# Two-stream modulated transformer layers followed by a mixer and MLP stack

A Trainium2 kernel in Tile, and a series of changes to it. Each change is traced through the code, then its result is given.

`first_block` runs attention, convolution, pooling and feed-forward layers over a latent stream of 512 tokens and a context stream of 256, and `second_block` continues on the latent stream. Most matmuls take fp32 data split into a high and a low F32R part and accumulate in PSUM tags "mm", "b2" and "acc"; the vector, scalar and gpsimd engines do norms, activations and evacuation. `ada` and `ada_vec` compute modulation rows into a DRAM tile `mods[l]`, which `ln_prep` and `first_h` later broadcast to all partitions. Generators are interleaved by `weave`, which in each turn advances every generator by its rate, and that fixes the order in which instructions are traced. Dependencies and slot waits follow this traced order, so a DRAM row must be stored by code that runs earlier than the code that reads it.

## The inputs

The reference program's inputs, by name, type and shape:

~~~text
x: float32 [1, 512, 1024]
c: float32 [1, 1024]
ctx: float32 [1, 256, 1024]
c_ctx: float32 [1024]
w_ada: float32 [2, 1024, 6144]
b_ada: float32 [2, 6144]
w_in: float32 [2, 1024, 7680]
b_in: float32 [2, 7680]
q_gain: float32 [2, 128]
k_gain: float32 [2, 128]
conv_dw_w: float32 [2, 31, 1024]
conv_dw_b: float32 [2, 1024]
conv_ln_g: float32 [2, 1024]
conv_ln_b: float32 [2, 1024]
conv_pw_w: float32 [2, 1024, 1024]
conv_pw_b: float32 [2, 1024]
pool_w: float32 [2, 4, 256, 256]
pool_scale: float32 [2, 1024]
w_out: float32 [2, 1024, 1024]
b_out: float32 [2, 1024]
ln1_g: float32 [2, 1024]
ln1_b: float32 [2, 1024]
ln2_g: float32 [2, 1024]
ln2_b: float32 [2, 1024]
w_up: float32 [2, 1024, 5632]
ffn_dw_w: float32 [2, 3, 2816]
ffn_dw_b: float32 [2, 2816]
w_down: float32 [2, 2816, 1024]
p_2: float32 [2, 1, 512, 256]
a_norm_2: float32 [1, 1024]
a_w_qkv_2: float32 [1, 1024, 2880]
a_w_o_2: float32 [1, 960, 1024]
b_norm_2: float32 [1, 1024]
b_w_in_2: float32 [1, 1024, 416]
b_q_norm_2: float32 [1, 256]
b_w_uq_2: float32 [1, 256, 1536]
b_kv_norm_2: float32 [1, 128]
b_w_ukv_2: float32 [1, 128, 2048]
b_w_o_2: float32 [1, 1024, 1024]
c_norm_2: float32 [0, 1024]
c_w_qkv_2: float32 [0, 1024, 3072]
c_rpb_2: float32 [0, 16, 15, 31]
c_w_o_2: float32 [0, 1024, 1024]
d_norm_2: float32 [0, 1024]
d_w_qkv_2: float32 [0, 1024, 3072]
d_lambda_q1_2: float32 [0, 64]
d_lambda_k1_2: float32 [0, 64]
d_lambda_q2_2: float32 [0, 64]
d_lambda_k2_2: float32 [0, 64]
d_subln_2: float32 [0, 128]
d_w_o_2: float32 [0, 1024, 1024]
mlp_norm_2: float32 [2, 1024]
w_up_2: float32 [2, 1024, 4096]
w_down_2: float32 [2, 4096, 1024]
ple_norm_2: float32 [2, 1024]
w_ple_gate_2: float32 [2, 1024, 1024]
w_ple_proj_2: float32 [2, 256, 1024]
final_norm_2: float32 [1024]
~~~

## The kernel

This version passes the check below. Parts that the changes do not touch are left out, as marked.

~~~python
import math
from contextlib import ExitStack
import numpy as np
import concourse.bass as bass
import concourse.tile as tile
from concourse import mybir
from concourse.masks import make_identity
F32 = mybir.dt.float32
F32R = mybir.dt.float32r
BF16 = mybir.dt.bfloat16
ALU = mybir.AluOpType
AF = mybir.ActivationFunctionType
AX = mybir.AxisListType
P = 128
D = 1024
KD = D // P
DEPTH = 2
LAT = 512
CTX = 256
DFF = 2816
LN_EPS = 1e-5
RMS_EPS = 1e-6
ALPHA = (2 * DEPTH) ** 0.25
WINDOWS = (2, 4, 8, 16)
NEG = -1e30
class Feat:
    def __init__(self, net, T, nch, tag="s8"):
        self.net, self.T, self.nch, self.tag = net, T, nch, tag
        self.per = 1024 // T
        self.tiles = [None] * ((nch + self.per - 1) // self.per)
    def tile(self, i):
        if self.tiles[i] is None:
            self.tiles[i] = self.net.sb([P, 2, self.per, self.T], F32R, self.tag)
        return self.tiles[i]
    def part(self, hl, c):
        return self.tile(c // self.per)[:, hl, c % self.per, :]
    def hi(self, c):
        return self.part(0, c)
    def lo(self, c):
        return self.part(1, c)
class Unit:
    def __init__(self, w, nk, no, rows=P):
        self.w, self.nk, self.no, self.rows = w, nk, no, rows
    def part(self, hl, k, c0, c1):
        return self.w[: self.rows, hl, k * self.no + c0 : k * self.no + c1]
class Stream:
    def __init__(self, name, s, T):
        self.name, self.s, self.T, self.nt = name, s, T, T // P
class Net:
    BUFS = {"s8": 12, "s4": 6, "w": 6, "raw": 3, "t2": 4, "pad": 3, "st": 12, "colst": 2, "br": 1}
    def __init__(self, ctx, tc, A, out):
        self.tc, self.nc, self.A, self.out = tc, tc.nc, A, out
        self.pool = ctx.enter_context(tc.tile_pool(name="sb", bufs=1))
        self.psum = ctx.enter_context(tc.tile_pool(name="ps", bufs=1, space=bass.MemoryType.PSUM))
        self.dpool = ctx.enter_context(tc.tile_pool(name="dr", bufs=1, space=bass.MemoryType.DRAM))
# ... lines 56 to 58 left out
    AUX = ("rope", "gain", "cols", "half", "colst", "pad", "junk", "vc", "br", "cond", "cond2", "cw", "sel",
           "rpa", "msk", "sta", "fa", "rpb", "gainb", "rp", "gbc")
    def open_aux(self):
        self.aux = self.tc.tile_pool(name=f"aux{self.n}", bufs=1, reuse_waits="tile")
        return self.aux
    def sb(self, shape, dt, tag, bufs=None):
        self.n += 1
        return (self.auxp if tag in self.AUX else self.pool).tile(shape, dt, tag=tag, name=f"{tag}_{self.n}", bufs=bufs or self.BUFS.get(tag, 1))
    def ps(self, tag):
        self.n += 1
        n = 1024 if tag == "b2" else 512
        return self.psum.tile([P, n], F32, tag=tag, name=f"{tag}_{self.n}", bufs={"b2": 2, "mm": 3, "acc": 1}[tag])
    def dram(self, shape):
        self.n += 1
        return self.dpool.tile(shape, F32, tag=f"d{self.n}", name=f"d{self.n}")
    def st(self):
        return self.sb([P, 16], F32, "st")
# ... lines 76 to 89 left out
    def split(self, hi, lo, src, eng=None):
        self.nc.scalar.copy(hi, src)
        (eng or self.nc.vector).tensor_sub(lo, src, hi.bitcast(F32))
# ... lines 93 to 103 left out
    def mm(self, out, l, r, first, last):
        mm = self.nc.tensor.matmul
        mm(out, lhsT=l[0], rhs=r[0], start=first, stop=False)
        mm(out, lhsT=l[0], rhs=r[1], start=False, stop=False)
        mm(out, lhsT=l[1], rhs=r[0], start=False, stop=last)
# ... lines 109 to 126 left out
    def add_row(self, out, b, n, first, last=False):
        self.nc.tensor.matmul(out, lhsT=self.ones, rhs=b[:, :n], start=first, stop=last)
    def fm_gemm(self, X, W, cols, cb, lead=0):
        nk = X.nch
        H = X.T // 2
        def products(us, pss, a, b):
            for u, ps in zip(us, pss):
                for k in range(nk):
                    l = [u.part(hl, k, 0, P) for hl in (0, 1)]
                    self.mm(ps[:, a:b], l, (X.hi(k)[:, a:b], X.lo(k)[:, a:b]), k == 0, k == nk - 1)
        if lead:
            held = []
            for starts in cols[:lead]:
# ... lines 140 to 142 left out
                held.append((us, pss))
            for g, (us, pss) in enumerate(held):
                products(us, pss, H, X.T)
                cb(g, *pss)
            yield
        for g, starts in enumerate(cols):
            if g < lead:
                continue
# ... lines 151 to 173 left out
    def tm_gemm(self, X, W, c0, n, cb, bias=None, bmul=1.0, k0=0, nk=None, kw0=None, toks=None, steps=False):
        nk = X.nch if nk is None else nk
        us = self.tm_units(W, c0, n, k0 if kw0 is None else kw0, nk)
        br = self.bias_row(bias, bmul) if bias is not None else None
        toks = toks or [lambda a, t=t: a[:, t * P : t * P + P] for t in range(X.T // P)]
        late = None
        for t, tk in enumerate(toks):
            ps = self.ps("mm")[:, :n]
            for k in range(nk):
                u, i = us[k]
                l = (tk(X.hi(k0 + k)[: u.rows]), tk(X.lo(k0 + k)[: u.rows]))
                r = [u.part(hl, i, 0, n) for hl in (0, 1)]
                self.mm(ps, l, r, k == 0, k == nk - 1 and br is None)
            if br is not None:
                self.add_row(ps, br, n, False, True)
            if late is not None:
                late()
            late = cb(t, ps)
            if steps:
                yield
        if late is not None:
            late()
        yield
    def bcast(self, dst, row):
        self.nc.sync.dma_start(dst, row.partition_broadcast(P))
    def transpose_in(self, src, X, t):
        nc = self.nc
        for c0 in range(0, X.nch, 8):
            ps = self.ps("b2").rearrange("p (c q) -> p c q", q=P)
            n = min(8, X.nch - c0)
            for c in range(n):
                nc.tensor.transpose(ps[:, c, :], src[:, (c0 + c) * P : (c0 + c + 1) * P], self.ident)
            for i in range(0, n, X.per):
                m = min(X.per, n - i)
                T = X.tile((c0 + i) // X.per)
                tk = slice(t * P, t * P + P)
                self.split(T[:, 0, :m, tk], T[:, 1, :m, tk], ps[:, i : i + m, :])
    def rsqrt(self, out, src, scale, eps):
        n = src.shape[-1]
        nc = self.nc
        nc.gpsimd.tensor_scalar(out, src, scalar1=scale, scalar2=eps, op0=ALU.mult, op1=ALU.add)
        nc.gpsimd.tensor_tensor(out=out, in0=out, in1=self.nhalf[:, :n], op=ALU.pow)
    def ln_stats(self, halves):
        nc = self.nc
        st = self.st()
        for i, h in enumerate(halves):
            nc.vector.bn_stats(out=st[:, 6 * i : 6 * i + 6], in_=h)
        mv = self.st()
# ... lines 222 to 224 left out
    def load_cols(self, l):
        nc, A = self.nc, self.A
        cols = self.sb([P, 424], F32, "cols")
        off = {}
        groups = [
            [("b_in", A["b_in"][l, 1536:7680], 48), ("dwb", A["conv_dw_b"][l], 8), ("lng", A["conv_ln_g"][l], 8),
             ("lnb", A["conv_ln_b"][l], 8), ("pwb", A["conv_pw_b"][l], 8), ("psc", A["pool_scale"][l], 8)],
            [("dww", A["conv_dw_w"][l, 0:16], 128)],
            [("dww2", A["conv_dw_w"][l, 16:31], 120)],
            [("fww", A["ffn_dw_w"][l], 66), ("fwb", A["ffn_dw_b"][l], 22)],
        ]
        c = 0
        for g in groups:
            tot = sum(n for _, _, n in g)
            stg = self.sb([P, P], F32, "colst")
            r = 0
            for name, ap, n in g:
                if len(ap.shape) == 2:
                    src = ap.rearrange("k (c p) -> (k c) p", p=P)
                else:
                    src = ap.rearrange("(c p) -> c p", p=P)
                nc.sync.dma_start(stg[r : r + n, :], src)
                off[name] = c + r
                r += n
            ps = self.ps("mm")
            nc.tensor.transpose(ps[:, :tot], stg[:tot, :], self.ident[:tot, :tot])
            nc.vector.tensor_copy(cols[:, c : c + tot], ps[:, :tot])
            c += tot
        half = self.sb([P, 48], F32, "half")
        nc.vector.tensor_scalar_mul(half[:, :32], cols[:, off["b_in"] + 8 : off["b_in"] + 40], 0.5)
        b = off["b_in"]
        nc.vector.tensor_scalar_mul(half[:, 0:8], cols[:, b + 8 : b + 16], 0.5)
        nc.vector.tensor_scalar_mul(half[:, 8:32], cols[:, b + 24 : b + 48], 0.5)
        nc.vector.tensor_scalar_mul(half[:, 32:48], cols[:, off["lng"] : off["lng"] + 16], 0.5)
        nc.vector.tensor_scalar_mul(cols[:, off["dww"] : off["dww"] + 248], cols[:, off["dww"] : off["dww"] + 248], 0.5)
        nc.vector.tensor_scalar_mul(cols[:, off["pwb"] : off["pwb"] + 8], cols[:, off["pwb"] : off["pwb"] + 8], 2.0)
        self.cl, self.off, self.half = cols, off, half
    def col(self, name, i):
        o = self.off[name] + i
        return self.cl[:, o : o + 1]
    def hcol(self, i):
        return self.half[:, i : i + 1]
    def ada_cond(self):
        nc, A = self.nc, self.A
        rows = self.sb([16, P], F32, "colst")
        nc.sync.dma_start(rows[0:8, :], A["c"][0].rearrange("(c p) -> c p", p=P))
        nc.sync.dma_start(rows[8:16, :], A["c_ctx"].rearrange("(c p) -> c p", p=P))
        ps = self.ps("mm")
        nc.tensor.transpose(ps[:, :16], rows, self.ident[:16, :16])
        s = self.sb([P, 16], F32, "cond")
        th = self.sb([P, 16], F32, "cond2")
        nc.vector.tensor_copy(s, ps[:, :16])
        nc.scalar.activation(th, s, AF.Tanh, scale=0.5)
        nc.vector.tensor_scalar_mul(s, s, 0.5)
        nc.vector.scalar_tensor_tensor(out=s, in0=th, scalar=1.0, in1=s, op0=ALU.add, op1=ALU.mult)
        self.cond = s
        self.cw = self.sb([P, KD, 4], F32R, "cw")
        for i in range(2):
            self.split(self.cw[:, :, 2 * i], self.cw[:, :, 2 * i + 1], s[:, 8 * i : 8 * i + 8])
        sel = self.A["k_sel"]
        self.sel = self.sb([32, 2], F32, "sel")
        nc.sync.dma_start(self.sel, sel)
    def ada_out(self, l, n, o, src, nrow):
        nc = self.nc
        kind = (n // 2) % 3
        nc.vector.tensor_scalar(o, src, scalar1=0.5 if kind == 2 else 1.0, scalar2=1.0 if kind == 1 else 0.0,
                                op0=ALU.mult, op1=ALU.add)
    def ada(self, l, n0, n1):
        nc, A = self.nc, self.A
        if l not in self.mods:
            self.mods[l] = self.dram([2, 6, D])
        mod = self.mods[l]
        for n in range(n0, n1):
            us = self.tm_units(A["w_ada"][l], n * 512, 512, 0, KD)
            ps = self.ps("mm")
            for k in range(KD):
                u, i = us[k]
                for hl in range(2):
                    nc.tensor.matmul(ps[:4, :], lhsT=self.cw[:, k, :], rhs=u.part(hl, i, 0, 512),
                                     start=(k == 0 and hl == 0), stop=(k == KD - 1 and hl == 1))
            r = self.sb([32, 512], F32, "t2")
            nc.gpsimd.memset(r, 0.0)
            nc.sync.dma_start(r[4:5, :], A["b_ada"][l, n * 512 : n * 512 + 512].unsqueeze(0))
            nc.scalar.copy(r[0:4, :], ps[:4, :])
            ps2 = self.ps("mm")
            nc.tensor.matmul(ps2[:2, :], lhsT=self.sel, rhs=r, start=True, stop=True)
            o = self.sb([2, 512], F32, "t2")
            self.ada_out(l, n, o, ps2[:2, :], 2)
            nc.sync.dma_start(mod[:, n // 2, (n % 2) * 512 : (n % 2) * 512 + 512], o)
            yield
    def ada_vec(self, l, n0, n1):
        nc, A = self.nc, self.A
        if l not in self.mods:
            self.mods[l] = self.dram([2, 6, D])
        mod = self.mods[l]
        for n in range(n0, n1):
            ns = 2 if n < 4 else 1
            acc = [self.sb([P, 512], F32, "t2") for _ in range(ns)]
            for k in range(0, KD, 2):
                raw = self.sb([P, 1024], F32, "raw")
                src = A["w_ada"][l][k * P : (k + 2) * P, n * 512 : n * 512 + 512]
                nc.sync.dma_start(raw.rearrange("p (k o) -> p k o", o=512), src.rearrange("(k p) o -> p k o", p=P))
                for i in range(2):
                    w = raw[:, i * 512 : i * 512 + 512]
                    for s in range(ns):
                        c = self.cond[:, 8 * s + k + i : 8 * s + k + i + 1]
                        if k + i == 0:
                            nc.vector.tensor_scalar_mul(acc[s], w, c)
                        else:
                            nc.vector.scalar_tensor_tensor(out=acc[s], in0=w, scalar=c, in1=acc[s],
                                                           op0=ALU.mult, op1=ALU.add)
            for s in range(ns):
                b = self.sb([1, 512], F32, "t2")
                nc.sync.dma_start(b, A["b_ada"][l, n * 512 : n * 512 + 512].unsqueeze(0))
                ps = self.ps("mm")
                nc.tensor.matmul(ps[:1, :], lhsT=self.ones128[:, 0:1], rhs=acc[s], start=True, stop=True)
                nc.vector.tensor_add(b, b, ps[:1, :])
                self.ada_out(l, n, b, b, 1)
                nc.sync.dma_start(mod[s, n // 2, (n % 2) * 512 : (n % 2) * 512 + 512].unsqueeze(0), b)
            yield
    def mod_rows(self, l, s, i):
        m = self.mods[l]
        return m[s, 3 * i + 1, :], m[s, 3 * i, :]
    def gate_row(self, l, s, i):
        return self.mods[l][s, 3 * i + 2, :]
    def first_h(self, S, x, l):
        nc = self.nc
        bc = self.sb([P, 2, D], F32, "s8")
        sc, sh = self.mod_rows(l, S.s, 0)
        self.bcast(bc[:, 0, :], sc)
        self.bcast(bc[:, 1, :], sh)
        X = Feat(self, S.T, KD)
        for t in range(S.nt):
            xt = self.sb([P, D], F32, "s4")
            nc.sync.dma_start(xt, x[t * P : t * P + P, :])
            nc.vector.tensor_mul(xt, xt, bc[:, 0, :])
            nc.vector.tensor_add(xt, xt, bc[:, 1, :])
            self.transpose_in(xt, X, t)
        return X
    def ln_prep(self, g, b, mod, gate):
        nc = self.nc
        t1 = self.sb([P, 2, D], F32, "s8")
        gb, bb = t1[:, 0, :], t1[:, 1, :]
        self.bcast(gb, g)
        self.bcast(bb, b)
        t3 = self.sb([P, D], F32, "s4")
        self.bcast(t3, gate)
        r = {"g": gb, "b": bb, "gate": t3}
        if mod is not None:
            t2 = self.sb([P, 2, D], F32, "s8")
            a, sh = t2[:, 0, :], t2[:, 1, :]
            self.bcast(a, mod[0])
            self.bcast(sh, mod[1])
            tmp = self.sb([P, D], F32, "s4")
            nc.gpsimd.tensor_mul(tmp, a, bb)
            nc.gpsimd.tensor_add(sh, tmp, sh)
            nc.gpsimd.tensor_mul(a, a, gb)
            r["A"], r["B"] = a, sh
        return r
    def ln_finish(self, S, y, t, st_in, bc, xout, h_out, done=None):
        nc = self.nc
        mv = self.st()
        nc.vector.bn_aggr(out=mv[:, 0:2], in_=st_in[:, 0:12].rearrange("p (a b) -> p a b", b=6))
        self.rsqrt(mv[:, 2:3], mv[:, 1:2], 1.0, LN_EPS)
        mu, rs = mv[:, 0:1], mv[:, 2:3]
        if "A" in bc:
            h = self.sb([P, D], F32, "s4")
            nc.vector.scalar_tensor_tensor(out=h, in0=y, scalar=mu, in1=bc["A"], op0=ALU.subtract, op1=ALU.mult)
            nc.vector.scalar_tensor_tensor(out=h, in0=h, scalar=rs, in1=bc["B"], op0=ALU.mult, op1=ALU.add)
            h_out(t, h)
        eng = nc.gpsimd if done is None else nc.vector
        nc.vector.scalar_tensor_tensor(out=mv[:, 3:4], in0=mu, scalar=-1.0, in1=rs, op0=ALU.mult, op1=ALU.mult)
        eng.tensor_scalar(y, y, scalar1=rs, scalar2=mv[:, 3:4], op0=ALU.mult, op1=ALU.add)
        eng.tensor_mul(y, y, bc["g"])
        eng.tensor_add(y, y, bc["b"])
        if xout is not None:
            nc.sync.dma_start(xout[t * P : t * P + P, :], y)
        if done is not None:
            done(t, y)
    def head_norm(self, ps, nh, gain, rope_t):
# ... lines 405 to 410 left out
        self.rsqrt(ss[:, 4 : 4 + nh], ss[:, 0:nh], 1.0 / P, RMS_EPS)
        q = self.sb([P, 2, 512], F32, "s4")
        q1, a = q[:, 0, :n], q[:, 1, :n]
        for h in range(nh):
            nc.vector.scalar_tensor_tensor(out=q1[:, h * P : h * P + P], in0=ps[:, h * P : h * P + P],
                                           scalar=ss[:, 4 + h : 5 + h], in1=gain, op0=ALU.mult, op1=ALU.mult)
        if rope_t is None:
            return q1
        def heads(v):
            return v.rearrange("p (h a f i) -> p h a f i", a=2, f=2, i=32)
        def table(i):
            v = self.rope[:, rope_t, i, :].rearrange("p (a i) -> p a i", a=2)
            return v.unsqueeze(1).to_broadcast([P, nh, 2, 32])
        b = self.sb([P, 512], F32, "t2")[:, :n]
        for f in range(2):
# ... lines 426 to 430 left out
    def heads_T(self, src, nh, dst):
        nc = self.nc
        ps = self.ps("acc")[:, : nh * P].rearrange("p (h q) -> p h q", q=P)
        for h in range(nh):
            nc.tensor.transpose(ps[:, h, :], src[:, h * P : h * P + P], self.ident)
        self.split(dst(0), dst(1), ps)
    def gains(self, l):
# ... lines 438 to 442 left out
    def kv(self, l, X, kT, V, tok0, rope):
        def cb(t, ps):
            k = self.head_norm(ps, 2, self.gain[:, 1, :], t if rope else None)
            self.split(V(0, t), V(1, t), ps[:, 256:512])
            def late():
                tp = self.ps("acc")[:, :256]
                o = tok0 + t * P
                for h in range(2):
                    self.nc.tensor.transpose(tp[:, h * P : h * P + P], k[:, h * P : h * P + P], self.ident)
                for h in range(2):
                    self.split(kT[h][:, 0, o : o + P], kT[h][:, 1, o : o + P], tp[:, h * P : h * P + P])
            return late
        return self.tm_gemm(X, self.A["w_in"][l], 1024, 512, cb, bias=self.A["b_in"][l, 1024:1536])
    def q_half(self, l, X, kv, rope, dst):
        def cb(t, ps):
            q = self.head_norm(ps, 4, self.gain[:, 0, :], t if rope else None)
            return lambda: self.heads_T(q, 4, lambda hl: dst(t)[:, hl, :, :])
        return self.tm_gemm(X, self.A["w_in"][l], kv * 512, 512, cb, bias=self.A["b_in"][l, kv * 512 : kv * 512 + 512])
    def attend(self, nt, q, kT, vs, nkeys, o_dram):
        nc = self.nc
        nkc = nkeys // P
        def values(t, h0, Ps):
            acc = self.ps("acc")[:, :256]
            for k0 in range(0, nkc, 4):
                n = min(4, nkc - k0)
                tp = self.ps("b2")
                for j in range(n):
                    for h in range(2):
                        nc.tensor.transpose(tp[:, j * 256 + h * P : j * 256 + h * P + P],
                                            Ps[h][:, (k0 + j) * P : (k0 + j + 1) * P], self.ident)
                hi = self.sb([P, 1024], F32R, "s4")
                lo = self.sb([P, 1024], F32R, "s4")
                self.split(hi[:, : n * 256], lo[:, : n * 256], tp[:, : n * 256])
                for j in range(n):
                    c = slice(j * 256, j * 256 + 256)
                    self.mm(acc, vs(k0 + j), (hi[:, c], lo[:, c]), k0 + j == 0, k0 + j == nkc - 1)
            o = self.sb([P, 512], F32, "t2")
            nc.scalar.copy(o[:, :256], acc)
            nc.sync.dma_start(o_dram(t, h0), o[:, :256].rearrange("p (h q) -> p h q", q=P))
        late = None
        for t in range(nt):
            qt = q(t)
            for h0 in (0, 2):
                Ps = []
                for h in (h0, h0 + 1):
                    S = self.ps("b2")
                    l = (qt[:, 0, h, :], qt[:, 1, h, :])
                    for a in range(0, nkeys, 512):
                        b = min(nkeys, a + 512)
                        self.mm(S[:, a:b], l, (kT[:, 0, a:b], kT[:, 1, a:b]), True, True)
                    s = self.st()
                    nc.vector.reduce_max(out=s[:, 0:1], in_=S[:, :nkeys], axis=AX.X, negate=True)
                    Pt = self.sb([P, 768], F32, "s4")
                    nc.scalar.activation(Pt[:, :nkeys], S[:, :nkeys], AF.Exp, bias=s[:, 0:1], accum_out=s[:, 1:2])
                    nc.vector.reciprocal(s[:, 2:3], s[:, 1:2])
                    nc.gpsimd.tensor_scalar(Pt[:, :nkeys], Pt[:, :nkeys], scalar1=s[:, 2:3], scalar2=1.0,
                                            op0=ALU.mult, op1=ALU.mult)
                    Ps.append(Pt)
                if late is not None:
                    values(*late)
                late = (t, h0, Ps)
                yield
        values(*late)
        yield
    def conv_gemm(self, l, S, X, convh, chains):
        nc = self.nc
        T = S.T
        def chain(j, pad):
            o = convh(j)
            nc.scalar.activation(o, pad[:, 0:T], AF.Identity, bias=self.col("dwb", j), scale=self.col("dww", j))
            for k in range(1, 31):
                yield
                nc.vector.scalar_tensor_tensor(out=o, in0=pad[:, k : k + T], scalar=self.col("dww", 8 * k + j), in1=o,
                                               op0=ALU.mult, op1=ALU.add)
        def cb(j, pa, pg):
            th = self.sb([P, 512], F32, "t2")[:, :T]
# ... lines 519 to 523 left out
            nc.scalar.activation(u, pa, AF.Identity, bias=self.col("b_in", j))
            nc.vector.scalar_tensor_tensor(out=u, in0=th, scalar=1.0, in1=u, op0=ALU.add, op1=ALU.mult)
            chains.append(chain(j, pad))
        return self.fm_gemm(X, self.A["w_in"][l], [(1536 + P * i, 2560 + P * i) for i in range(8)], cb)
    def gate1(self, l, S, X, sig):
        nc = self.nc
        def cb(j, ps):
            o = sig(j)
            nc.scalar.activation(o, ps, AF.Tanh, bias=self.hcol(16 + j), scale=0.5)
            nc.gpsimd.tensor_scalar(o, o, scalar1=0.5, scalar2=0.5, op0=ALU.mult, op1=ALU.add)
        return self.fm_gemm(X, self.A["w_in"][l], [(5632 + P * i,) for i in range(8)], cb)
    def gate0(self, l, S, X, m, o_dram):
        nc = self.nc
        def cb(j, ps):
            th = self.sb([P, 512], F32, "t2")[:, : S.T]
            nc.scalar.activation(th, ps, AF.Tanh, bias=self.hcol(8 + j), scale=0.5)
            o = self.sb([P, 512], F32, "t2")[:, : S.T]
            nc.sync.dma_start(o, o_dram[:, j, :])
            nc.vector.scalar_tensor_tensor(out=m(j), in0=th, scalar=1.0, in1=o, op0=ALU.add, op1=ALU.mult)
        return self.fm_gemm(X, self.A["w_in"][l], [(4608 + P * i,) for i in range(8)], cb)
    def pool_branch(self, l, S, X, m, between):
        nc, A = self.nc, self.A
        T = S.T
# ... lines 547 to 602 left out
    def conv_ln(self, l, S, convh, C):
        nc = self.nc
        T, nt = S.T, S.nt
        R = self.sb([P, 2, 512], F32, "s4")
# ... lines 607 to 633 left out
        def cb(j, ps):
            v = self.sb([P, 512], F32, "t2")[:, : S.T]
            nc.vector.scalar_tensor_tensor(out=v, in0=ps, scalar=self.col("pwb", j), in1=sig(j), op0=ALU.add, op1=ALU.mult)
            nc.vector.tensor_add(v, v, m(j))
            self.split(M.hi(j), M.lo(j), v)
# ... lines 639 to 642 left out
        def get(c):
            i = c // per
            if tiles[i] is None:
                tiles[i] = self.sb([P, per, T], F32, tag)
            return tiles[i][:, c % per, :]
# ... lines 648 to 652 left out
        def get(t):
            if t // 2 not in ys:
                ys[t // 2] = self.sb([P, 2, D], F32, "s8")
            return ys[t // 2][:, t % 2, :]
# ... lines 657 to 673 left out
    def ffn(self, l, S, X, bc, xin, xout, h_out, done=None, y=None, lead=False):
        nc, A = self.nc, self.A
        T = S.T
        y = y or self.ytiles()
        groups = [(0, 8), (8, 16), (16, 22)]
        def up(H, j0, j1):
            def cb(i, pa, pu):
                j = j0 + i
                pad = self.sb([P, T + 30], F32, "pad")
                nc.gpsimd.memset(pad[:, 0:1], 0.0)
                nc.gpsimd.memset(pad[:, T + 1 : T + 2], 0.0)
                nc.scalar.copy(pad[:, 1 : T + 1], pa)
                a = self.sb([P, 512], F32, "t2")[:, :T]
                nc.vector.tensor_scalar(a, pad[:, 0:T], scalar1=self.col("fww", j), scalar2=self.col("fwb", j),
                                        op0=ALU.mult, op1=ALU.add)
                for k in (1, 2):
                    nc.vector.scalar_tensor_tensor(out=a, in0=pad[:, k : k + T], scalar=self.col("fww", 22 * k + j), in1=a,
                                                   op0=ALU.mult, op1=ALU.add)
                th = self.sb([P, 512], F32, "t2")[:, :T]
                nc.scalar.activation(th, a, AF.Tanh, scale=0.5)
                nc.vector.scalar_tensor_tensor(out=a, in0=th, scalar=1.0, in1=a, op0=ALU.add, op1=ALU.mult)
                nc.vector.tensor_mul(a, a, pu)
                self.split(H.hi(i), H.lo(i), a)
            return self.fm_gemm(X, A["w_up"][l], [(c * P, DFF + c * P) for c in range(j0, j1)], cb, lead=1 if lead and j0 == 0 else 0)
        sts = [self.st() for _ in range(S.nt)]
        def down(H, gi, j0, j1):
            last = gi == len(groups) - 1
            for n in range(2):
                cs = slice(n * 512, n * 512 + 512)
                def cb(t, ps, n=n, cs=cs):
                    yt = y(t)
                    if gi == 0:
                        nc.scalar.copy(yt[:, cs], ps)
                        return
                    nc.vector.tensor_add(yt[:, cs], yt[:, cs], ps)
                    if not last:
                        return
                    b = bc()
                    xt = self.sb([P, 512], F32, "t2")
                    nc.sync.dma_start(xt, xin[t * P : t * P + P, cs])
                    nc.vector.tensor_mul(yt[:, cs], yt[:, cs], b["gate"][:, cs])
                    nc.vector.scalar_tensor_tensor(out=yt[:, cs], in0=xt, scalar=ALPHA, in1=yt[:, cs], op0=ALU.mult, op1=ALU.add)
                    nc.vector.bn_stats(out=sts[t][:, 6 * n : 6 * n + 6], in_=yt[:, cs])
                    if n == 1:
                        self.ln_finish(S, yt, t, sts[t], b, xout, h_out, done)
                yield from self.tm_gemm(H, A["w_down"][l], n * 512, 512, cb, kw0=j0)
        for gi, (j0, j1) in enumerate(groups):
            H = Feat(self, T, j1 - j0)
            yield from up(H, j0, j1)
            yield from down(H, gi, j0, j1)
# ... lines 724 to 729 left out
    def rms_to(self, g, tag="gbc"):
        return RmsTo(self, g, tag)
# ... lines 732 to 735 left out
            def cb(t, ps, n=n, cs=cs):
                nc.vector.tensor_add(x(t)[:, cs], x(t)[:, cs], ps)
                if n == 1 and done is not None:
                    done(t, x(t))
            yield from self.tm_gemm(X, W, n * 512, 512, cb, k0=k0, nk=nk, kw0=kw0)
    def mlp(self, i, x, X, done):
        nc, A = self.nc, self.A
        W1, W2 = A["w_up_2"][i], A["w_down_2"][i]
        for g in range(4):
            H = Feat(self, LAT, 8)
# ... lines 746 to 762 left out
            def cb(t, ps, cs=cs):
                nc.scalar.activation(pj(t)[:, cs], ps, AF.Copy, scale=0.5)
# ... lines 765 to 780 left out
        def bc(a):
            return a.unsqueeze(1).to_broadcast([P, nh, a.shape[-1]])
# ... lines 783 to 786 left out
    def mixer_a(self, x, X, done):
        nc, A = self.nc, self.A
        W = A["a_w_qkv_2"][0]
# ... lines 790 to 795 left out
        def toks(g, t):
            if g == 0:
                return lambda a: a[:, t * P : t * P + P]
            return lambda a: a.rearrange("p (i r) -> p r i", r=4)[:, t, :]
        def natural(a, g):
            r = (1, 4, 4)[g]
            return a.rearrange("p (i r) -> p r i", r=r)
        stats = self.sb([P, 3, 4, 16], F32, "sta")
        Os = []
        for g in range(3):
            T = []
# ... lines 807 to 820 left out
            V = self.sb([P, 4, 320], F32, "s8")
            def cbv(t, ps, V=V):
                nc.scalar.copy(V[:, t, :], ps)
            yield from self.tm_gemm(X, W, 1920 + 320 * g, 320, cbv, toks=tk)
            qT, kT = T
            O = self.sb([P, 4, 384], F32, "s8")
# ... lines 827 to 829 left out
            for t in range(4):
# ... lines 831 to 840 left out
                for h0 in range(0, 5, 2 * hpb):
                    hs = list(range(h0, min(5, h0 + 2 * hpb)))
                    S = self.ps("b2")
# ... lines 844 to 859 left out
                PT = []
# ... lines 861 to 903 left out
        OT = Feat(self, LAT, 8)
# ... lines 905 to 925 left out
    def mixer_b(self, x, X, done):
# ... lines 927 to 932 left out
        CQ, CK = Feat(self, LAT, 2), Feat(self, LAT, 1)
        KR = self.sb([P, 2, 512], F32R, "s4")
# ... lines 935 to 954 left out
        OT = Feat(self, LAT, 8)
        for hg in range(4):
            QT = [self.sb([P, 2, 2, 512], F32R, "s8") for _ in range(2)]
            KT = [self.sb([P, 2, 2, 512], F32R, "s8") for _ in range(2)]
            V = self.sb([P, 2, 4, 256], F32R, "s8")
# ... lines 960 to 971 left out
            for h in range(4):
                ps = self.ps("mm")
                l = [u.part(hl, 0, h * P, h * P + 64) for hl in (0, 1)]
                self.mm(ps[:64, :], l, (CK.hi(0), CK.lo(0)), True, True)
                kt = KT[h // 2]
                self.split(kt[:64, 0, h % 2, :], kt[:64, 1, h % 2, :], ps[:64, :])
                nc.vector.tensor_copy(kt[64:96, :, h % 2, :], KR.bitcast(F32)[64:96])
            for t in range(4):
                ps = self.ps("mm")[:, :256]
                tk = slice(t * P, t * P + P)
                r = [u.w[:, hl, 0:512].rearrange("p (h d) -> p h d", d=P)[:, :, 64:128] for hl in (0, 1)]
                self.mm(ps, (CK.hi(0)[:, tk], CK.lo(0)[:, tk]), r, True, True)
                self.split(V[:, 0, t, :], V[:, 1, t, :], ps)
            yield
            for h in range(4):
                Pt = []
                for t in range(4):
                    S = self.ps("mm")
                    tk = slice(t * P, t * P + P)
                    l = [QT[h // 2][:96, hl, h % 2, tk] for hl in (0, 1)]
                    r = [KT[h // 2][:96, hl, h % 2, :] for hl in (0, 1)]
                    self.mm(S, l, r, True, True)
                    s = self.st()
                    nc.vector.reduce_max(out=s[:, 0:1], in_=S, axis=AX.X, negate=True)
                    if t % 2 == 0:
                        pp = self.sb([P, 2, 512], F32, "s4")
                    p = pp[:, t % 2, :]
                    nc.scalar.activation(p, S, AF.Exp, bias=s[:, 0:1], accum_out=s[:, 1:2])
                    nc.vector.reciprocal(s[:, 2:3], s[:, 1:2])
                    nc.gpsimd.tensor_scalar(p, p, scalar1=s[:, 2:3], scalar2=1.0, op0=ALU.mult, op1=ALU.mult)
                    Pt.append(p)
                acc = self.ps("acc")
                for kc in range(0, 4, 2):
                    tp = self.ps("b2")
                    for j in range(2):
                        for t in range(4):
                            nc.tensor.transpose(tp[:, j * 512 + t * P : j * 512 + t * P + P],
                                                Pt[t][:, (kc + j) * P : (kc + j + 1) * P], self.ident)
                    hi = self.sb([P, 1024], F32R, "s4")
                    lo = self.sb([P, 1024], F32R, "s4")
                    self.split(hi, lo, tp)
                    for j in range(2):
                        c = slice((h // 2) * P, (h // 2) * P + P)
                        self.mm(acc, (V[:, 0, kc + j, c], V[:, 1, kc + j, c]),
                                (hi[:, j * 512 : j * 512 + 512], lo[:, j * 512 : j * 512 + 512]), kc + j == 0, kc + j == 3)
                r = slice(64 * (h % 2), 64 * (h % 2) + 64)
                c = 2 * hg + h // 2
                self.split(OT.hi(c)[r], OT.lo(c)[r], acc[r, :])
                yield
        yield from self.add_out(OT, A["b_w_o_2"][0], x, done)
class RmsTo:
    def __init__(self, net, g, tag="gbc"):
        self.net, self.g, self.tag, self.bc, self.feat = net, g, tag, None, None
    @property
    def X(self):
        if self.feat is None:
            self.feat = Feat(self.net, LAT, KD)
        return self.feat
    def step(self, t, xt):
        net = self.net
        if self.bc is None:
            self.bc = net.sb([P, D], F32, self.tag)
            net.bcast(self.bc, self.g)
        rs = net.rms_scale(xt)
        h = net.sb([P, D], F32, "s4")
        net.nc.vector.scalar_tensor_tensor(out=h, in0=xt, scalar=rs, in1=self.bc, op0=ALU.mult, op1=ALU.mult)
        net.transpose_in(h, self.X, t)
def run(*gens):
    for g in gens:
        for _ in g:
            pass
def weave(*gens):
    live = [list(g) for g in gens]
    while live:
        for e in list(live):
            e.append(0) if len(e) == 2 else None
            e[2] += e[1]
            while e[2] >= 1:
                e[2] -= 1
                if next(e[0], "end") == "end":
                    live.remove(e)
                    break
def first_block(net, stop=None):
# ... lines 1055 to 1060 left out
    def chain_work(chains, n):
        while n > 0 and chains:
            for c in list(chains[:2]):
                if next(c, "end") == "end":
                    chains.remove(c)
                n -= 1
    def mix(l, S, X, kT, vs, nkeys, rope, bc_mod, xin, xout, h_out, before_out=None, extra=None):
        od = net.dram([P, KD, S.T])
        m = net.chunked(S.T)
        convh = net.chunked(S.T)
# ... lines 1071 to 1073 left out
        def attn():
            for kv in range(2):
                qt = {}
                def dst(t, qt=qt):
                    if t // 2 not in qt:
                        qt[t // 2] = net.sb([P, 2, 2, 4, P], F32R, "s8")
                    return qt[t // 2][:, t % 2]
# ... lines 1081 to 1085 left out
        for _ in attn():
            n += 1
            chain_work(chains, 14 if S.nt == 4 else 16)
            if extra is not None and n % 2 == 0:
                next(extra, None)
            if n % 3 == 0 or S.nt == 2:
                next(conv, None)
        sig = net.chunked(S.T)
        def rest():
            yield from conv
            yield from net.pool_branch(l, S, X, m, net.gate0(l, S, X, m, od))
        for _ in rest():
            chain_work(chains, 12)
            if extra is not None:
                next(extra, None)
        chain_work(chains, 1000)
        C = Feat(net, S.T, KD)
        weave((net.conv_ln(l, S, convh, C), 1.5), (net.gate1(l, S, X, sig), 1))
        M = Feat(net, S.T, KD)
        bc = net.ln_prep(A["ln1_g"][l], A["ln1_b"][l], bc_mod, net.gate_row(l, S.s, 0))
        run(net.pointwise(l, S, C, sig, m, M))
        net.pool_share = 0
        if before_out is not None:
            before_out()
        run(net.out_ln(S, M, A["w_out"][l], A["b_out"][l], bc, xin, xout, h_out))
    xd = {(S.name, i): net.dram([S.T, D]) for S in (lat, cx) for i in range(3)}
    hd = {k: net.dram([S.T, D]) for k, S in (("c0", cx), ("l0", lat), ("c1", cx))}
    def h_dram(dst):
        def f(t, h):
            nc.sync.dma_start(dst[t * P : t * P + P, :], h)
        return f
    def h_feat(X):
        def f(t, h):
            net.transpose_in(h, X, t)
        return f
    def reload(S, src):
        X = Feat(net, S.T, KD)
        for t in range(S.nt):
            h = net.sb([P, D], F32, "s4")
            nc.sync.dma_start(h, src[t * P : t * P + P, :])
            net.transpose_in(h, X, t)
        return X
    def keys(l):
        kv = [net.sb([P, 2048], F32R, "s8") for _ in range(2)]
        kT = [k[:, :1536].rearrange("p (h t) -> p h t", h=2) for k in kv]
        Vc = [k[:, 1536:].rearrange("p (t d) -> p t d", t=2) for k in kv]
        return kT, lambda hl, t: Vc[hl][:, t, :]
    def lat_keys(l, X, kT, Vc):
        Vl = net.sb([P, 2, 4, 256], F32R, "s8")
        run(net.kv(l, X, kT, lambda hl, t: Vl[:, hl, t, :], CTX, True))
        def vs(kc, kv):
            c = slice(kv * P, kv * P + P)
            return [(Vc(hl, kc) if kc < 2 else Vl[:, hl, kc - 2, :])[:, c] for hl in (0, 1)]
        return vs
    def bc_of(l, S, nxt):
        memo = []
        def f():
            if not memo:
                memo.append(net.ln_prep(A["ln2_g"][l], A["ln2_b"][l], net.mod_rows(l + 1, S.s, 0) if nxt else None,
                                        net.gate_row(l, S.s, 1)))
            return memo[0]
        return f
    Xc = net.first_h(cx, c0, 0)
    net.gains(0)
    net.load_cols(0)
    kT, Vc = keys(0)
    run(net.kv(0, Xc, kT, Vc, 0, False))
    Xl = []
    mix(0, cx, Xc, kT, lambda kc, kv: [Vc(hl, kc)[:, kv * P : kv * P + P] for hl in (0, 1)], CTX, False,
        net.mod_rows(0, 1, 1), c0, xd["ctx", 0], h_dram(hd["c0"]),
        before_out=lambda: Xl.append(net.first_h(lat, x0, 0)), extra=net.ada(0, 4, 12))
    Xl = Xl[0]
    vs = lat_keys(0, Xl, kT, Vc)
    Xcf = []
    mix(0, lat, Xl, kT, vs, LAT + CTX, True, net.mod_rows(0, 0, 1), x0, xd["lat", 0], h_dram(hd["l0"]),
        before_out=lambda: Xcf.append(reload(cx, hd["c0"])))
    if stop == "mix0":
        return xd["lat", 0], xd["ctx", 0]
    weave((net.ffn(0, cx, Xcf[0], bc_of(0, cx, True), xd["ctx", 0], None, h_dram(hd["c1"])), 1),
          (net.ada_vec(1, 0, 4), 0.25))
    Xf = reload(lat, hd["l0"])
    X1 = Feat(net, LAT, KD)
    weave((net.ffn(0, lat, Xf, bc_of(0, lat, True), xd["lat", 0], xd["lat", 1], h_feat(X1)), 1),
          (net.ada_vec(1, 4, 12), 0.4))
    if stop == "ffn0":
        return xd["lat", 1], hd["c1"]
    net.load_cols(1)
    net.gains(1)
    Xc1 = reload(cx, hd["c1"])
    kT, Vc = keys(1)
    run(net.kv(1, Xc1, kT, Vc, 0, False))
    vs = lat_keys(1, X1, kT, Vc)
    Xf = Feat(net, LAT, KD)
    mix(1, lat, X1, kT, vs, LAT + CTX, True, net.mod_rows(1, 0, 1), xd["lat", 1], xd["lat", 2], h_feat(Xf))
    if stop == "mix1":
        return xd["lat", 2], None
    if stop == "ffn1":
        xf = net.dram([LAT, D])
        run(net.ffn(1, lat, Xf, bc_of(1, lat, False), xd["lat", 2], xf, None))
        return xf, None
    x = net.ytiles()
    norm = net.rms_to(A["a_norm_2"][0], "s4")
    run(net.ffn(1, lat, Xf, bc_of(1, lat, False), xd["lat", 2], None, None, norm.step, x, lead=True))
    return x, norm.X
def second_block(net, x, X, out, stop=None):
    nc, A = net.nc, net.A
    A = net.A
    def store(t, xt):
        nc.sync.dma_start(out[t * P : t * P + P, :], xt)
    for i in range(DEPTH):
        norm = net.rms_to(A["mlp_norm_2"][i])
        tap = store if stop == f"s_mix{i}" else norm.step
        run(net.mixer_a(x, X, tap) if i == 0 else net.mixer_b(x, X, tap))
        if stop == f"s_mix{i}":
            return
        X = norm.X
        norm = net.rms_to(A["ple_norm_2"][i])
        tap = store if stop == f"s_mlp{i}" else norm.step
        run(net.mlp(i, x, X, tap))
        if stop == f"s_mlp{i}":
            return
        X = norm.X
        if i == DEPTH - 1:
            g = net.sb([P, D], F32, "s4")
            net.bcast(g, A["final_norm_2"])
            def last(t, xt):
                rs = net.rms_scale(xt)
                h = net.sb([P, D], F32, "s4")
                nc.vector.scalar_tensor_tensor(out=h, in0=xt, scalar=rs, in1=g, op0=ALU.mult, op1=ALU.mult)
                store(t, h)
            tap = last
# ... lines 1217 to 1220 left out
        X = norm.X
def build(nc, arrays, stop=None):
    A = {}
    for name, a in arrays.items():
        A[name] = nc.dram_tensor(f"in_{name}", list(a.shape), mybir.dt.from_np(a.dtype), kind="ExternalInput").ap()
    out = nc.dram_tensor("out_0_dram", [1, LAT, D], F32, kind="ExternalOutput").ap()
    with tile.TileContext(nc) as tc, ExitStack() as ctx:
        net = Net(ctx, tc, A, out)
        if stop in ("mix0", "ffn0", "mix1", "ffn1"):
            with net.open_aux() as net.auxp:
                x, c = first_block(net, stop)
            nc.sync.dma_start(out[0], x)
        else:
            with net.open_aux() as net.auxp:
# ... lines 1235 to 1249 left out
    def rot(r, pos):
        inv = f(500000.0) ** (-np.arange(0, 2 * r, 2, dtype=f) / f(2 * r))
        a = pos.astype(f)[:, None] * inv[None, :]
        c, s = np.cos(a).astype(f), np.sin(a).astype(f)
        return np.concatenate([c, c, -s, s], 1)
# ... lines 1255 to 1275 left out
~~~

## The check

Each version is built for the chip and then run in the instruction-level simulator with its race detector on. The run must end, and the outputs must be finite and agree with the reference within bounds. A version can fail by a data race (a PSUM bank conflict among them), a semaphore race, a deadlock, NaN or inf, wrong values, a read of memory that it has not written, or a refusal by the build. The simulator fills memory that was never written with NaN and refuses most reads of bytes that still belong to an earlier tile. Tile gives a tile its slot at its first write; tiles of one tag take their slots in the order in which the code first writes them, while other ready work may be reordered; a deadlock over slots is found when the kernel is built.

## Change 1, to the kernel above

~~~diff
--- before.py
+++ after.py
@@ -317,31 +317,37 @@
         if l not in self.mods:
             self.mods[l] = self.dram([2, 6, D])
         mod = self.mods[l]
+        def finish(n, acc):
+            for s, v in enumerate(acc):
+                b = self.sb([1, 512], F32, "t2")
+                nc.sync.dma_start(b, A["b_ada"][l, n * 512 : n * 512 + 512].unsqueeze(0))
+                ps = self.ps("acc")
+                nc.tensor.matmul(ps[:1, :], lhsT=self.ones128[:, 0:1], rhs=v, start=True, stop=True)
+                nc.vector.tensor_add(b, b, ps[:1, :])
+                self.ada_out(l, n, b, b, 1)
+                nc.sync.dma_start(mod[s, n // 2, (n % 2) * 512 : (n % 2) * 512 + 512].unsqueeze(0), b)
+        late = None
         for n in range(n0, n1):
-            ns = 2 if n < 4 else 1
-            acc = [self.sb([P, 512], F32, "t2") for _ in range(ns)]
+            at = self.sb([P, 2, 512], F32, "s4")
+            acc = [at[:, s, :] for s in range(2 if n < 4 else 1)]
             for k in range(0, KD, 2):
                 raw = self.sb([P, 1024], F32, "raw")
                 src = A["w_ada"][l][k * P : (k + 2) * P, n * 512 : n * 512 + 512]
                 nc.sync.dma_start(raw.rearrange("p (k o) -> p k o", o=512), src.rearrange("(k p) o -> p k o", p=P))
                 for i in range(2):
                     w = raw[:, i * 512 : i * 512 + 512]
-                    for s in range(ns):
+                    for s, v in enumerate(acc):
                         c = self.cond[:, 8 * s + k + i : 8 * s + k + i + 1]
                         if k + i == 0:
-                            nc.vector.tensor_scalar_mul(acc[s], w, c)
+                            nc.vector.tensor_scalar_mul(v, w, c)
                         else:
-                            nc.vector.scalar_tensor_tensor(out=acc[s], in0=w, scalar=c, in1=acc[s],
-                                                           op0=ALU.mult, op1=ALU.add)
-            for s in range(ns):
-                b = self.sb([1, 512], F32, "t2")
-                nc.sync.dma_start(b, A["b_ada"][l, n * 512 : n * 512 + 512].unsqueeze(0))
-                ps = self.ps("mm")
-                nc.tensor.matmul(ps[:1, :], lhsT=self.ones128[:, 0:1], rhs=acc[s], start=True, stop=True)
-                nc.vector.tensor_add(b, b, ps[:1, :])
-                self.ada_out(l, n, b, b, 1)
-                nc.sync.dma_start(mod[s, n // 2, (n % 2) * 512 : (n % 2) * 512 + 512].unsqueeze(0), b)
-            yield
+                            nc.vector.scalar_tensor_tensor(out=v, in0=w, scalar=c, in1=v, op0=ALU.mult, op1=ALU.add)
+                if k == KD // 2 and late is not None:
+                    finish(*late)
+                yield
+            late = (n, acc)
+        finish(*late)
+        yield
     def mod_rows(self, l, s, i):
         m = self.mods[l]
         return m[s, 3 * i + 1, :], m[s, 3 * i, :]
@@ -1162,11 +1168,11 @@
     if stop == "mix0":
         return xd["lat", 0], xd["ctx", 0]
     weave((net.ffn(0, cx, Xcf[0], bc_of(0, cx, True), xd["ctx", 0], None, h_dram(hd["c1"])), 1),
-          (net.ada_vec(1, 0, 4), 0.25))
+          (net.ada_vec(1, 0, 4), 0.75))
     Xf = reload(lat, hd["l0"])
     X1 = Feat(net, LAT, KD)
     weave((net.ffn(0, lat, Xf, bc_of(0, lat, True), xd["lat", 0], xd["lat", 1], h_feat(X1)), 1),
-          (net.ada_vec(1, 4, 12), 0.4))
+          (net.ada_vec(1, 4, 12), 1.25))
     if stop == "ffn0":
         return xd["lat", 1], hd["c1"]
     net.load_cols(1)
~~~

The change accumulates `ada_vec`'s sums in one "s4" tile, splits each block into four yielded steps with `finish` deferred to the next block on PSUM tag "acc", and sets the weave rates to 0.75 and 1.25. Two things are to be checked: whether `at` and its predecessor always find "s4" slots beside `ffn`'s tiles, and whether `finish` for block 3 is traced before `ln_prep` reads `mods[1]`.

`at` is first written at k = 0 of its block and last read by `finish`, called at `k == KD // 2` of the next block or after the loop, so at most two are live. `ffn` takes "s4" for `t3`, kept from `bc()` on, and for `tmp` or `h`, each consumed within the call that makes it. Four tiles against six slots leave no wait on a later tile.

A block has four steps, so `finish` for block 3 is step 17, and at 0.75 that is turn 23 (17.25). `bc()` first runs in the last group's `down`, after four `down` yields and 22 column pairs. The kernel's four-step `ada_vec` stores block 3 in turn 16 and must precede the same broadcast, so `up` yields at least 12 times over three calls. That takes a yield inside the loop over `cols`; at one per pair, the pace of the printed `lead` branch with `lead=1`, `bc()` comes no earlier than turn 27, after 23.

Blocks 4 to 11 fill rows 2 to 5, read only by `mix(1, ...)` and later code, after the second `weave` returns.

Verdict: it passes the check.

Result: the version passed the check.

## Change 2, to the kernel above

~~~diff
--- before.py
+++ after.py
@@ -1166,7 +1166,7 @@
     Xf = reload(lat, hd["l0"])
     X1 = Feat(net, LAT, KD)
     weave((net.ffn(0, lat, Xf, bc_of(0, lat, True), xd["lat", 0], xd["lat", 1], h_feat(X1)), 1),
-          (net.ada_vec(1, 4, 12), 0.4))
+          (net.ada_vec(1, 4, 12), 0.9))
     if stop == "ffn0":
         return xd["lat", 1], hd["c1"]
     net.load_cols(1)
~~~

The change raises the rate at which `ada_vec(1, 4, 12)` is woven into the latent `ffn` of layer 0 from 0.4 to 0.9. Two things are to be checked: whether the four "t2" slots serve `acc` and `b` together with `ffn`'s `a`, `th` and `xt` without a cyclic wait, and whether each `mods[1]` row is written before the code that reads it.

In `ffn` the callback in `up` makes `a` and `th`, and the one in `down` makes `xt`; each is read for the last time inside the same callback. For n of 4 and above `ns` is 1, so a step of `ada_vec` makes one `acc` and one `b`, and both have their last reader before `yield`. No "t2" tile is therefore live across a yield, and at most two are live at any point of the traced order. A new tile can only wait for readers that stand earlier in the traced order, at whatever turn the step falls, so four slots cannot close a circle.

Blocks 4 to 11 store rows `n // 2` = 2 to 5 of `mods[1]`, and at 0.9 the eighth step falls in turn 9. The woven `ffn` reads `net.mod_rows(l + 1, S.s, 0)`, which is rows 1 and 0, stored during the earlier `weave`. Rows 2 to 5 are read through `gate_row(l, S.s, 0)`, `net.mod_rows(1, 0, 1)` and `net.gate_row(l, S.s, 1)` in layer 1. That code runs after `weave` has emptied `live`, so every store precedes its read.

Verdict: it passes the check.

Result: the version passed the check.

## Change 3, to the kernel above

~~~diff
--- before.py
+++ after.py
@@ -1162,7 +1162,7 @@
     if stop == "mix0":
         return xd["lat", 0], xd["ctx", 0]
     weave((net.ffn(0, cx, Xcf[0], bc_of(0, cx, True), xd["ctx", 0], None, h_dram(hd["c1"])), 1),
-          (net.ada_vec(1, 0, 4), 0.25))
+          (net.ada_vec(1, 0, 4), 0.65))
     Xf = reload(lat, hd["l0"])
     X1 = Feat(net, LAT, KD)
     weave((net.ffn(0, lat, Xf, bc_of(0, lat, True), xd["lat", 0], xd["lat", 1], h_feat(X1)), 1),
~~~

The change raises the rate at which `ada_vec(1, 0, 4)` is woven into the context `ffn` of layer 0 from 0.25 to 0.65. Two things are to be checked: whether all four blocks are written to `mods[1]` before `ln_prep` broadcasts `mod_rows(1, 1, 0)`, and whether two `acc` tiles and `b` fit in the four "t2" slots alongside `ffn`'s `a` and `th`.

`ada_vec(1, 0, 4)` has one yield per block, and with `ns` = 2 each step stores its block for both streams before that yield. `weave` advances `ffn` first in each turn and then adds the rate, so the fourth step falls in turn 16 at 0.25 and in turn 7 at 0.65 (7 × 0.65 = 4.55). The reader is `self.bcast(a, mod[0])` and the `sh` broadcast after it, reached through `b = bc()` in the last group's `down`. The turn of that call depends only on `ffn`'s own yields, which the rate leaves alone. The kernel is correct with block 3 stored in turn 16, so the call lies beyond turn 16, and turn 7 precedes it.

One step makes `acc[0]`, `acc[1]` and a `b` for each stream: four "t2" tiles for four slots. Every one has its last reader before the `yield`. `ffn`'s `a` and `th` begin and end inside one callback, and `xt` does too. No "t2" tile is held across a yield, so each new tile waits only for readers already traced.

Verdict: it passes the check.

Result: the version passed the check.

## Change 4, on top of change 1

~~~diff
--- before.py
+++ after.py
@@ -1168,7 +1168,7 @@
     if stop == "mix0":
         return xd["lat", 0], xd["ctx", 0]
     weave((net.ffn(0, cx, Xcf[0], bc_of(0, cx, True), xd["ctx", 0], None, h_dram(hd["c1"])), 1),
-          (net.ada_vec(1, 0, 4), 0.75))
+          (net.ada_vec(1, 0, 4), 0.25))
     Xf = reload(lat, hd["l0"])
     X1 = Feat(net, LAT, KD)
     weave((net.ffn(0, lat, Xf, bc_of(0, lat, True), xd["lat", 0], xd["lat", 1], h_feat(X1)), 1),
~~~

The change lowers the rate at which the stepwise `ada_vec(1, 0, 4)` is woven into the context `ffn` of layer 0 from 0.75 to 0.25. Two things are to be checked: whether "s4" slots suffice while `at` tiles stay live over more `ffn` steps, and whether the `finish` calls for blocks 0 to 3 are all traced before `bc()` makes `ln_prep` read `mods[1]`.

An `at` tile lives from k = 0 of its block until `finish` in the third step of the next or after the loop, so two are live at most, however many turns the steps span. `ffn` adds `t3` and either `tmp` or `h`. Four tiles fit in six "s4" slots.

Block n takes steps 4n + 1 to 4n + 4. `finish` for blocks 0 to 3 is traced in steps 7, 11, 15 and 17, which at 0.25 are turns 28, 44, 60 and 68. `b = bc()` runs in the last group's `down`, ahead of which stand 22 column pairs of `up` and four `down` yields. One turn a pair, the pace of the printed `lead` branch with `lead=1`, puts the call in turn 27; two turns a pair would put it in turn 49.

There `self.bcast(a, mod[0])` reads row 1 of `mods[1]` for the context stream, which blocks 2 and 3 fill. Neither is stored before turn 60. Since the read is traced first, the later stores wait for it rather than it for them. The whole row is unwritten DRAM, and the broadcast for `a` reads NaN for every partition.

Verdict: it produces NaN or inf.

Result: the version produced NaN or inf.

~~~text
NonfiniteError: d1460_9219 has 131072 nan elements, 100%
~~~
